# A change to a kernel

A Trainium2 kernel in Tile. Each change is traced through the code before it is run; then its result is given, and at the end why.

## The reference

~~~python
import jax, jax.numpy as jnp
from jax import lax
import numpy as np
D_MODEL = 1024
BATCH = 1
SEQ = 2048
DEPTH = 1
D_MIX = D_MODEL
D_A = D_MIX // 2
D_B = D_MIX - D_A
CHUNK = 128
H_A = 4
HD_A = D_A // H_A
H_B = 4
HD_B = D_B // H_B
CONV_W = 31
D_FF = 4 * D_MODEL
IN_COLS = 2 * D_A + 2 * D_B
EPS = 1e-6
kernel_name = "hybrid_sgu_conformer_conv_block"
def rms_norm(x, g):
    xf = x.astype(jnp.float32)
    y = xf * lax.rsqrt(jnp.mean(xf * xf, axis=-1, keepdims=True) + EPS)
    return (y * g.astype(jnp.float32)).astype(x.dtype)
def layer_norm(x, g, b):
    xf = x.astype(jnp.float32)
    mu = jnp.mean(xf, axis=-1, keepdims=True)
    var = jnp.mean(jnp.square(xf - mu), axis=-1, keepdims=True)
    y = (xf - mu) * lax.rsqrt(var + EPS)
    return (y * g.astype(jnp.float32) + b.astype(jnp.float32)).astype(x.dtype)
def spatial_gating(u_a, v_a, ln_g, ln_b, w_s, b_s):
    bsz, seq, _ = u_a.shape
    u = jax.nn.gelu(u_a, approximate=False)
    v = layer_norm(jax.nn.gelu(v_a, approximate=False), ln_g, ln_b)
    v = v.reshape(bsz, seq // CHUNK, CHUNK, H_A, HD_A)
    mask = jnp.tril(jnp.ones((CHUNK, CHUNK), dtype=w_s.dtype))
    w = w_s * mask[None]
    mixed = jnp.einsum('hts,bcshd->bcthd', w, v)
    mixed = mixed + jnp.transpose(b_s)[None, None, :, :, None]
    return u * mixed.reshape(bsz, seq, D_A)
def conformer_conv(val_b, gate_b, conv_w, conv_b, ln_g, ln_b):
    bsz, seq, _ = val_b.shape
    g = val_b * jax.nn.sigmoid(gate_b)
    c = lax.conv_general_dilated(
        g, conv_w[:, None, :].astype(g.dtype),
        window_strides=(1,), padding=[(CONV_W - 1, 0)],
        dimension_numbers=('NWC', 'WIO', 'NWC'),
        feature_group_count=D_B)
    c = c + conv_b
    c = layer_norm(c.reshape(bsz, seq, H_B, HD_B),
                   ln_g.reshape(H_B, HD_B), ln_b.reshape(H_B, HD_B))
    return jax.nn.silu(c).reshape(bsz, seq, D_B)
def setup_inputs(seed: int = 0) -> dict:
    key = jax.random.key(seed)
    ks = jax.random.split(key, 20)
    f32 = jnp.float32
    nrm = lambda k, shape, scale: jax.random.normal(k, shape, f32) * scale
    return {
        "x": jax.random.normal(ks[0], (BATCH, SEQ, D_MODEL), f32),
        "norm1_g": 1.0 + nrm(ks[1], (DEPTH, D_MODEL), 0.05),
        "w_in": nrm(ks[2], (DEPTH, D_MODEL, IN_COLS), D_MODEL ** -0.5),
        "sgu_ln_g": 1.0 + nrm(ks[3], (DEPTH, D_A), 0.05),
        "sgu_ln_b": nrm(ks[4], (DEPTH, D_A), 0.02),
        "sgu_w": nrm(ks[5], (DEPTH, H_A, CHUNK, CHUNK), CHUNK ** -0.5),
        "sgu_b": 1.0 + nrm(ks[6], (DEPTH, H_A, CHUNK), 0.1),
        "conv_w": nrm(ks[7], (DEPTH, CONV_W, D_B), CONV_W ** -0.5),
        "conv_b": nrm(ks[8], (DEPTH, D_B), 0.02),
        "conv_ln_g": 1.0 + nrm(ks[9], (DEPTH, D_B), 0.05),
        "conv_ln_b": nrm(ks[10], (DEPTH, D_B), 0.02),
        "w_out": nrm(ks[11], (DEPTH, D_MIX, D_MODEL), D_MIX ** -0.5),
        "norm2_g": 1.0 + nrm(ks[12], (DEPTH, D_MODEL), 0.05),
        "w_ff1": nrm(ks[13], (DEPTH, D_MODEL, D_FF), D_MODEL ** -0.5),
        "w_ff2": nrm(ks[14], (DEPTH, D_FF, D_MODEL), D_FF ** -0.5),
        "final_g": 1.0 + nrm(ks[15], (D_MODEL,), 0.05),
    }
def reference(x, norm1_g, w_in, sgu_ln_g, sgu_ln_b, sgu_w, sgu_b, conv_w, conv_b,
              conv_ln_g, conv_ln_b, w_out, norm2_g, w_ff1, w_ff2, final_g):
    for l in range(DEPTH):
        h = rms_norm(x, norm1_g[l])
        proj = jnp.einsum('bsd,dc->bsc', h, w_in[l])
        u_a = proj[..., :D_A]
        v_a = proj[..., D_A:2 * D_A]
        val_b = proj[..., 2 * D_A:2 * D_A + D_B]
        gate_b = proj[..., 2 * D_A + D_B:]
        a_out = spatial_gating(u_a, v_a, sgu_ln_g[l], sgu_ln_b[l], sgu_w[l], sgu_b[l])
        b_out = conformer_conv(val_b, gate_b, conv_w[l], conv_b[l],
                               conv_ln_g[l], conv_ln_b[l])
        mix = jnp.concatenate([a_out, b_out], axis=-1)
        x = x + jnp.einsum('bsc,cd->bsd', mix, w_out[l])
        h = rms_norm(x, norm2_g[l])
        f = jnp.square(jax.nn.relu(jnp.einsum('bsd,df->bsf', h, w_ff1[l])))
        x = x + jnp.einsum('bsf,fd->bsd', f, w_ff2[l])
    return rms_norm(x, final_g)
_drawn_inputs = setup_inputs
def setup_inputs(seed=0):
    import zlib
    import numpy as np
    out = dict(_drawn_inputs(seed))
    spreads = {}
    factors = {'sgu_ln_g': 4.247,
     'sgu_ln_b': 24.792,
     'conv_b': 4.045,
     'conv_ln_b': 7.055,
     'conv_ln_g': 3.636,
     'sgu_b': 2.922}
    for name, (base, spread) in spreads.items():
        noise = np.random.default_rng([zlib.crc32(name.encode()), seed]).standard_normal(out[name].shape)
        drawn = base * np.exp(spread * noise) if base else spread * noise
        out[name] = __import__('jax').numpy.asarray(drawn.astype(out[name].dtype))
    for name, factor in factors.items():
        out[name] = (out[name] * factor).astype(out[name].dtype)
    return out
~~~

## The kernel

This version passes the check below. Lines that stand in the diff are not repeated here, as marked.

~~~python
from contextlib import ExitStack
import concourse.bass as bass
import concourse.tile as tile
from concourse import mybir
from concourse.masks import make_identity
from concourse._compat import with_exitstack
F32 = mybir.dt.float32
F32R = mybir.dt.float32r
BF16 = mybir.dt.bfloat16
AF = mybir.ActivationFunctionType
ALU = mybir.AluOpType
P = 128
D = 1024
S = 2048
NB = 4
TB = 512
KD = D // P
NF = 32
TAPS = 31
HALO = TAPS - 1
EPS = 1e-6
V_G1, V_G2, V_LNG, V_LNB, V_CB, V_CG, V_CBE = 0, 8, 16, 20, 24, 28, 32
V_FG = 36
V_CW = 44
NV = V_CW + 4 * TAPS
# ... lines 26 to 38 stand in the diff
    tc: tile.TileContext,
    x: bass.AP,
    xt: bass.AP,
    w_ct: bass.AP,
    w_v: bass.AP,
    w_o: bass.AP,
    w_1: bass.AP,
    w_2: bass.AP,
    sgu_wt: bass.AP,
    sgu_b: bass.AP,
    vecs: bass.AP,
# ... lines 50 to 55 stand in the diff
    act = ctx.enter_context(tc.tile_pool(name="act", bufs=A_SLOTS))
    resid = ctx.enter_context(tc.tile_pool(name="resid", bufs=8))
    gpool = ctx.enter_context(tc.tile_pool(name="gpool", bufs=G_SLOTS))
    t2 = ctx.enter_context(tc.tile_pool(name="t2", bufs=T_SLOTS))
    small = ctx.enter_context(tc.tile_pool(name="small", bufs=4))
    ps_mm = ctx.enter_context(tc.tile_pool(name="ps_mm", bufs=4, space=bass.MemoryType.PSUM))
    ps_cv = ctx.enter_context(tc.tile_pool(name="ps_cv", bufs=2, space=bass.MemoryType.PSUM))
# ... lines 63 to 72 stand in the diff
    def split(src, hi, lo):
        nc.scalar.copy(hi, src)
        nc.gpsimd.tensor_tensor(lo, src, hi.bitcast(F32), op=ALU.subtract)
# ... lines 76 to 454 stand in the diff
    import numpy as np
    import concourse.bacc as bacc
    from concourse.bass_utils import run_bass_kernel_spmd
    def c(a):
        return np.ascontiguousarray(a)
    xs = np.asarray(x)[0]
    wi, wo = np.asarray(w_in)[0], np.asarray(w_out)[0]
    w1, w2 = np.asarray(w_ff1)[0], np.asarray(w_ff2)[0]
    def cols(a):
        return np.asarray(a)[0].reshape(-1, P).T
    cw = np.asarray(conv_w)[0].reshape(TAPS, 4, P).transpose(2, 1, 0).reshape(P, 4 * TAPS)
    arrays = {
        "x": c(xs),
        "xt": c(xs.reshape(NB, TB, 4, 2, P).transpose(0, 2, 4, 3, 1)),
        "w_ct": c(wi.reshape(KD, P, 16, P).transpose(2, 1, 0, 3)),
        "w_v": c(wi[:, 512:1024].reshape(4, 2, P, 512).transpose(0, 2, 1, 3)),
        "w_o": c(wo.reshape(KD, P, KD, P).transpose(2, 1, 0, 3)),
        "w_1": c(w1.reshape(KD, P, NF, P).transpose(2, 1, 0, 3)),
        "w_2": c(w2.reshape(NF, P, D)),
        "sgu_wt": c(np.asarray(sgu_w)[0].transpose(0, 2, 1)),
        "sgu_b": c(np.asarray(sgu_b)[0]),
        "vecs": c(np.concatenate(
# ... lines 477 to 490 stand in the diff
~~~

## The check

Each version is built for the chip and then run in the instruction-level simulator with its race detector on. The run must end, and the outputs must be finite and agree with the reference within bounds. A version can fail by a data race, a semaphore race, a deadlock, NaN or inf, wrong values, a read of memory that it has not written, or a refusal by the build. The simulator fills memory that was never written with NaN and refuses most reads of bytes that still belong to an earlier tile. Tile gives a tile its slot at its first write; tiles of one tag take their slots in the order in which the code first writes them, while other ready work may be reordered; a deadlock over slots is found when the kernel is built. The race detector takes semaphore waits and drains, with what follows from them, as order. Queue order serves between TensorE's matmuls and transposes, except in the row-tile case below; on another engine it does not order a compute instruction's write after an earlier compute instruction's read, whatever the distance. It also counts as data races, when nothing orders them, two engines on one PSUM bank and 32-partition quadrant, reads included; two matmuls from different row tiles of one tiling mode into one bank and quadrant; and two Pool instructions in which different Q7 cores both read or both write the same 16 partitions, the cores being counted from each operand's start partition. A wait on an engine's compute instruction covers its earlier compute instructions. Most reads of SBUF or PSUM bytes last written under another tensor's name are refused, padding included.

## Change 1, to the kernel above

~~~diff
--- before.py
+++ after.py
@@ -26,13 +26,23 @@
 CH = 2
 W_SLOTS = 10
 R_SLOTS = 2
-A_SLOTS = 22
-G_SLOTS = 6
-T_SLOTS = 9
-AHEAD = 5
-BG = 7
-BG_F = 3
-CONV_LAG = 2
+A_SLOTS = 20
+G_SLOTS = 17
+T_SLOTS = 8
+AHEAD = 3
+LAG = 1.5
+class Clocked:
+    def __init__(self, engine, cost):
+        self.engine, self.cost, self.time = engine, cost, 0.0
+    def __getattr__(self, name):
+        op = getattr(self.engine, name)
+        def call(out, *args, **kwargs):
+            n = 1
+            for d in out.shape[1:]:
+                n *= d
+            self.time += self.cost(n)
+            return op(out, *args, **kwargs)
+        return call
 @with_exitstack
 def hybrid_block_kernel(
     ctx: ExitStack,
@@ -50,6 +60,8 @@
     out: bass.AP,
 ):
     nc = tc.nc
+    dve = Clocked(nc.vector, lambda n: 0.12 + n / 960.0)
+    pe = Clocked(nc.tensor, lambda n: n / 2400.0)
     const = ctx.enter_context(tc.tile_pool(name="const", bufs=1))
     wpool = ctx.enter_context(tc.tile_pool(name="wpool", bufs=W_SLOTS))
     rpool = ctx.enter_context(tc.tile_pool(name="rpool", bufs=R_SLOTS))
@@ -63,10 +75,14 @@
     ps_tp = ctx.enter_context(tc.tile_pool(name="ps_tp", bufs=2, space=bass.MemoryType.PSUM))
     def tmp(name, dtype=F32):
         return t2.tile([P, 512], dtype, tag="tmp", name=name)
+    def held(name):
+        return gpool.tile([P, HALO + TB], F32, tag="g", name=name)[:, :TB]
     def mm_tile(name):
         return ps_mm.tile([P, 512], F32, tag="mm", name=name)
     def tp_tile(name):
         return ps_tp.tile([P, 512], F32, tag="tp", name=name)
+    def tiny(name, n=4):
+        return small.tile([P, n], F32, tag=f"{name}{n}", name=name)
     def act_pair(name):
         return (act.tile([P, 1024], F32R, tag="act", name=f"{name}_hi"),
                 act.tile([P, 1024], F32R, tag="act", name=f"{name}_lo"))
@@ -76,379 +92,440 @@
     def halves(pair):
         return [(pair[0][:, a * 512:a * 512 + 512], pair[1][:, a * 512:a * 512 + 512])
                 for a in range(2)]
-    def mm3(ps, terms):
-        n = len(terms)
-        for i, ((lh, ll), (rh, rl)) in enumerate(terms):
-            nc.tensor.matmul(ps, lh, rh, start=(i == 0), stop=False)
-            nc.tensor.matmul(ps, lh, rl, start=False, stop=False)
-            nc.tensor.matmul(ps, ll, rh, start=False, stop=(i == n - 1))
-    def cut(hl, sl):
+    def mm3(ps, lhs, rhs, start, stop):
+        (lh, ll), (rh, rl) = lhs, rhs
+        pe.matmul(ps, lh, rh, start=start, stop=False)
+        pe.matmul(ps, lh, rl, start=False, stop=False)
+        pe.matmul(ps, ll, rh, start=False, stop=stop)
+    def blk(hl, k):
+        sl = slice(k * P, k * P + P)
         return hl[0][:, sl], hl[1][:, sl]
-    def blk(hl, k):
-        return cut(hl, slice(k * P, k * P + P))
     def col_ap(c):
         return w_ct[c].rearrange("p k c -> p (k c)")
-    stream = []
-    order_g = [c for j in range(4) for c in (12 + j, 8 + j)]
-    def plan_g():
-        stream.extend(col_ap(c) for c in order_g)
-    def plan_v():
-        stream.extend(w_v[kp].rearrange("p a c -> p (a c)") for kp in range(4))
-        stream.extend(col_ap(j) for j in range(4))
-    def plan_o():
-        stream.extend(w_o[d].rearrange("p k c -> p (k c)") for d in range(KD))
-    def plan_f():
-        for c in range(NF // CH):
-            stream.extend(w_1[c * CH + f].rearrange("p k c -> p (k c)") for f in range(CH))
-            stream.extend(w_2[c * CH + f] for f in range(CH))
-    loaded = []
+    stage_weights = {
+        "g": [col_ap(c) for j in range(4) for c in (12 + j, 8 + j)],
+        "v": [w_v[kp].rearrange("p a c -> p (a c)") for kp in range(4)]
+        + [col_ap(j) for j in range(4)],
+        "o": [w_o[d].rearrange("p k c -> p (k c)") for d in range(KD)],
+        "f": [ap for c in range(NF // CH) for ap in
+              [w_1[c * CH + f].rearrange("p k c -> p (k c)") for f in range(CH)]
+              + [w_2[c * CH + f] for f in range(CH)]],
+    }
+    stream = [ap for stage in "vgvgvgovgofoof" for ap in stage_weights[stage]]
+    raws, loaded = [], []
     taken = [0]
+    def load_w(n):
+        while len(raws) < min(n, len(stream)):
+            raw = rpool.tile([P, 1024], F32, tag="raw", name="raw")
+            nc.sync.dma_start(raw, stream[len(raws)])
+            raws.append(raw)
     def prefetch(n):
-        while len(loaded) < min(taken[0] + n, len(stream)):
+        while len(loaded) < min(n, len(stream)):
+            load_w(len(loaded) + 1)
             hi = wpool.tile([P, 1024], F32R, tag="w", name="w_hi")
             lo = wpool.tile([P, 1024], F32R, tag="w", name="w_lo")
-            raw = rpool.tile([P, 1024], F32, tag="raw", name="raw")
-            nc.sync.dma_start(raw, stream[len(loaded)])
-            split(raw, hi, lo)
+            split(raws[len(loaded)], hi, lo)
             loaded.append((hi, lo))
+            load_w(len(loaded) + R_SLOTS - 1)
     def next_w():
-        prefetch(AHEAD)
+        prefetch(taken[0] + 1 + AHEAD)
         taken[0] += 1
         return loaded[taken[0] - 1]
+    vec = const.tile([P, NV], F32, name="vec")
+    nc.sync.dma_start(vec, vecs)
     ident = const.tile([P, P], F32, name="ident")
     make_identity(nc, ident)
     ones = const.tile([P, P], F32, name="ones")
     nc.vector.memset(ones, 1.0)
     nhalf = const.tile([P, 1], F32, name="nhalf")
     nc.vector.memset(nhalf, -0.5)
-    vec = const.tile([P, NV], F32, name="vec")
-    nc.sync.dma_start(vec, vecs)
+    wt = const.tile([P, 4, P], F32, name="wt")
+    cbias = const.tile([P, 4, P], F32, name="cbias")
     def v(off, j):
         return vec[:, off + j:off + j + 1]
-    def rsqrt(dst, src, mul, ve):
-        nc.vector.tensor_scalar(ve, src, mul, EPS, op0=ALU.mult, op1=ALU.add)
-        nc.gpsimd.tensor_tensor(dst, ve, nhalf.to_broadcast(list(dst.shape)), op=ALU.pow)
+    def rsqrt(dst, src, mul):
+        ve = tiny("ve")
+        dve.tensor_scalar(ve, src, mul, EPS, op0=ALU.mult, op1=ALU.add)
+        nc.gpsimd.tensor_tensor(dst, ve, nhalf.to_broadcast([P, 4]), op=ALU.pow)
     waiting, chains, tails = [], [], []
-    def conv_chain(j, g, done):
+    def conv_chain(j, g, dst):
         acc = ps_cv.tile([P, 512], F32, tag="cv", name="acc")
-        cw = V_CW + j * TAPS
-        nc.vector.tensor_scalar(
-            acc, g[:, 0:TB], vec[:, cw:cw + 1], v(V_CB, j), op0=ALU.mult, op1=ALU.add)
-        yield
         c = None
-        for k in range(1, TAPS):
-            if k == TAPS - 1:
-                c = tmp("c")
-            nc.vector.scalar_tensor_tensor(
-                acc if c is None else c, g[:, k:k + TB], vec[:, cw + k:cw + k + 1], acc,
-                op0=ALU.mult, op1=ALU.add)
-            yield
-        tails.append([CONV_LAG, conv_tail(j, c, done)])
-    def conv_tail(j, c, done):
+        for k in range(TAPS):
+            cw = V_CW + j * TAPS + k
+            w = vec[:, cw:cw + 1]
+            if k == 0:
+                dve.tensor_scalar(acc, g[:, 0:TB], w, v(V_CB, j), op0=ALU.mult, op1=ALU.add)
+            else:
+                if k == TAPS - 1:
+                    c = tmp("c")
+                dve.scalar_tensor_tensor(
+                    acc if c is None else c, g[:, k:k + TB], w, acc, op0=ALU.mult, op1=ALU.add)
+            yield
+        tails.append([dve.time + LAG, conv_tail(j, c, dst)])
+    def conv_tail(j, c, dst):
         pt = tp_tile("ct")
         st = small.tile([P, 4, 6], F32, tag="st", name="st")
         mv = small.tile([P, 4, 2], F32, tag="mv", name="mv")
-        rs = small.tile([P, 4], F32, tag="rs", name="rs")
-        ve = small.tile([P, 4], F32, tag="ve", name="ve")
-        ch = tmp("ch")
-        for i in range(4):
-            nc.tensor.transpose(pt[:, i * P:(i + 1) * P], c[:, i * P:(i + 1) * P], ident)
-        for i in range(4):
-            nc.vector.bn_stats(st[:, i, :], pt[:, i * P:(i + 1) * P])
-            nc.vector.bn_aggr(mv[:, i, :], st[:, i, :])
-        rsqrt(rs, mv[:, :, 1], 1.0, ve)
-        for i in range(4):
-            nc.vector.tensor_scalar(
-                ch[:, i * P:(i + 1) * P], pt[:, i * P:(i + 1) * P], mv[:, i, 0:1], rs[:, i:i + 1],
-                op0=ALU.subtract, op1=ALU.mult)
-        yield
+        rs = tiny("rs")
+        for i in range(4):
+            pe.transpose(pt[:, i * P:(i + 1) * P], c[:, i * P:(i + 1) * P], ident)
+        for i in range(4):
+            dve.bn_stats(st[:, i, :], pt[:, i * P:(i + 1) * P])
+        for i in range(4):
+            dve.bn_aggr(mv[:, i, :], st[:, i, :])
+        rsqrt(rs, mv[:, :, 1], 1.0)
+        yield dve.time + 2 * LAG
+        for i in range(4):
+            dve.tensor_scalar(
+                c[:, i * P:(i + 1) * P], pt[:, i * P:(i + 1) * P], mv[:, i, 0:1],
+                rs[:, i:i + 1], op0=ALU.subtract, op1=ALU.mult)
+        yield dve.time + LAG
         pb = tp_tile("cb")
         for i in range(4):
-            nc.tensor.transpose(pb[:, i * P:(i + 1) * P], ch[:, i * P:(i + 1) * P], ident)
-        y = gpool.tile([P, HALO + TB], F32, tag="g", name="y")
-        nc.scalar.activation(y[:, :TB], pb, AF.Silu, scale=v(V_CG, j), bias=v(V_CBE, j))
-        done(j, y[:, :TB])
-    def step(n):
+            pe.transpose(pb[:, i * P:(i + 1) * P], c[:, i * P:(i + 1) * P], ident)
+        y = held("y")
+        nc.scalar.activation(y, pb, AF.Silu, scale=v(V_CG, j), bias=v(V_CBE, j))
+        dst[4 + j] = y
+        yield None
+    def background():
         for t in list(tails):
-            t[0] -= 1
-            if t[0] <= 0:
-                if next(t[1], 0) == 0:
+            if pe.time >= t[0]:
+                t[0] = next(t[1])
+                if t[0] is None:
                     tails.remove(t)
-        for _ in range(n):
+        while dve.time < pe.time:
             while len(chains) < 2 and waiting:
                 chains.append(waiting.pop(0))
             if not chains:
+                dve.time = pe.time
                 return
             ch = chains.pop(0)
             if next(ch, 0) != 0:
                 chains.append(ch)
-    def flush():
-        while waiting or chains or tails:
-            step(BG)
-    def norm1_stats(b):
-        ss = small.tile([P, 4], F32, tag="ss", name="ss1")
-        ve = small.tile([P, 4], F32, tag="ve", name="ve")
-        r1 = small.tile([P, 4], F32, tag="r1", name="r1")
-        for i in range(4):
-            xin = rpool.tile([P, 1024], F32, tag="raw", name="xin")
-            nc.sync.dma_start(xin, x[(4 * b + i) * P:(4 * b + i + 1) * P, :])
+    queue = []
+    def tick(n=2):
+        background()
+        while n and queue:
+            if next(queue[0], 0) == 0:
+                queue.pop(0)
+            else:
+                n -= 1
+    def drain():
+        while queue:
+            if next(queue[0], 0) == 0:
+                queue.pop(0)
+    def norm1(b, r):
+        ss = tiny("ss")
+        xin = []
+        def load(i):
+            xin.append(act.tile([P, 1024], F32, tag="act", name="xin"))
+            nc.sync.dma_start(xin[i], x[(4 * b + i) * P:(4 * b + i + 1) * P, :])
+        load(0)
+        for i in range(4):
+            if i < 3:
+                load(i + 1)
+            yield
             junk = t2.tile([P, 1024], BF16, tag="tmp", name="junk")
-            nc.scalar.activation(junk, xin, AF.Square, accum_out=ss[:, i:i + 1])
-        rsqrt(r1, ss, 1.0 / D, ve)
-        return r1
-    def spread(r):
+            nc.scalar.activation(junk, xin[i], AF.Square, accum_out=ss[:, i:i + 1])
+        rsqrt(r, ss, 1.0 / D)
+    def spread(r, ps):
+        dg = tmp("dg")
+        for i in range(4):
+            dve.tensor_scalar_mul(dg[:, i * P:(i + 1) * P], ident, r[:, i:i + 1])
+        yield
+        pe.matmul(ps, ones, dg, start=True, stop=True)
+    def make_h(b, h):
+        r = tiny("r1")
+        yield from norm1(b, r)
+        yield
         ps = tp_tile("rbc")
-        dg = tmp("dg")
-        for i in range(4):
-            nc.vector.tensor_scalar_mul(dg[:, i * P:(i + 1) * P], ident, r[:, i:i + 1])
-        nc.tensor.matmul(ps, ones, dg, start=True, stop=True)
-        return ps
-    def make_h(b):
-        ps = spread(norm1_stats(b))
-        h = []
+        yield from spread(r, ps)
+        hf = []
+        def load(k):
+            hf.append(tmp("hf"))
+            nc.sync.dma_start(hf[k], xt[b, k // 2, :, k % 2, :])
+        load(0)
+        for k in range(KD):
+            if k < KD - 1:
+                load(k + 1)
+            yield
+            if k % 2 == 0:
+                pair = halves(act_pair("h"))
+            dve.scalar_tensor_tensor(
+                hf[k], hf[k], v(V_G1, k), ps, op0=ALU.mult, op1=ALU.mult)
+            split(hf[k], *pair[k % 2])
+            h.append(pair[k % 2])
+    def split_mix(src, mix):
+        pair = None
+        for k in range(KD):
+            if k % 2 == 0:
+                pair = halves(act_pair("m"))
+            split(src[k], *pair[k % 2])
+            mix.append(pair[k % 2])
+            yield
+    def load_resid(b, xr):
         for kp in range(4):
-            for a, hl in enumerate(halves(act_pair("h"))):
-                hf = tmp("hf")
-                nc.sync.dma_start(hf, xt[b, kp, :, a, :])
-                nc.vector.scalar_tensor_tensor(
-                    hf, hf, v(V_G1, 2 * kp + a), ps, op0=ALU.mult, op1=ALU.mult)
-                split(hf, *hl)
-                h.append(hl)
-        return h
-    def proj_cols(h, name):
+            t = resid.tile([P, 1024], F32, tag="xr", name="xr")
+            tc.keep_in_program_order(
+                nc.sync.dma_start(t, xt[b, kp].rearrange("p a t -> p (a t)")))
+            xr += [t[:, 0:512], t[:, 512:1024]]
+            yield
+    def square_add(acc, src):
+        sq = tmp("sq")
+        nc.scalar.activation(sq, src, AF.Square)
+        if not acc:
+            acc.append(sq)
+        else:
+            nc.gpsimd.tensor_tensor(acc[0], acc[0], sq, op=ALU.add)
+    def rms(acc, ps):
+        yield
+        pc = tp_tile("ssum")
+        for i in range(4):
+            pe.matmul(pc[:, i:i + 1], acc[0][:, i * P:(i + 1) * P], ones[:, 0:1],
+                      start=True, stop=True)
+        r = tiny("r1")
+        rsqrt(r, pc[:, 0:4], 1.0 / D)
+        yield
+        yield from spread(r, ps)
+    def make_h2(xr, acc, ht):
+        ps = tp_tile("rbc2")
+        yield from rms(acc, ps)
+        for k in range(KD):
+            yield
+            if k % 2 == 0:
+                pair = halves(act_pair("h2"))
+            hf = tmp("hf")
+            dve.scalar_tensor_tensor(hf, xr[k], v(V_G2, k), ps, op0=ALU.mult, op1=ALU.mult)
+            split(hf, *pair[k % 2])
+            ht.append(pair[k % 2])
+    def finish(b, xr, acc):
+        ps = tp_tile("rbc3")
+        yield from rms(acc, ps)
+        for kp in range(4):
+            yield
+            o = act.tile([P, 1024], F32, tag="act", name="o")
+            for a in range(2):
+                dve.scalar_tensor_tensor(
+                    o[:, a * 512:a * 512 + 512], xr[2 * kp + a], v(V_FG, 2 * kp + a), ps,
+                    op0=ALU.mult, op1=ALU.mult)
+            nc.sync.dma_start(out[b, kp].rearrange("p a t -> p (a t)"), o)
+    def columns(h, name):
         w = next_w()
         ps = mm_tile(name)
-        mm3(ps, [(blk(w, k), h[k]) for k in range(KD)])
+        for k in range(KD):
+            mm3(ps, blk(w, k), h[k], k == 0, k == KD - 1)
         return ps
-    prev = [None] * 4
-    def stage_g(b, h, done):
+    halo = [None] * 4
+    def stage_g(b, h, dst, late, r_rows=None):
         for j in range(4):
-            pg = proj_cols(h, "pg")
+            pg = columns(h, "pg")
             sg = tmp("sg")
-            nc.scalar.activation(sg, pg, AF.Sigmoid)
-            step(BG)
-            pv = proj_cols(h, "pv")
+            if r_rows is None:
+                nc.scalar.activation(sg, pg, AF.Sigmoid)
+            else:
+                dve.tensor_tensor(sg, pg, r_rows, op=ALU.mult)
+                nc.scalar.activation(sg, sg, AF.Sigmoid)
+                nc.gpsimd.tensor_tensor(sg, sg, r_rows, op=ALU.mult)
+            if late:
+                late.pop()()
+            tick()
+            pv = columns(h, "pv")
             g = gpool.tile([P, HALO + TB], F32, tag="g", name="g")
             if b == 0:
                 nc.gpsimd.memset(g[:, :HALO], 0.0)
             else:
-                nc.gpsimd.tensor_copy(g[:, :HALO], prev[j])
-            nc.vector.tensor_tensor(g[:, HALO:], pv, sg, op=ALU.mult)
+                nc.gpsimd.tensor_copy(g[:, :HALO], halo[j])
+            dve.tensor_tensor(g[:, HALO:], pv, sg, op=ALU.mult)
             if b < NB - 1:
-                prev[j] = small.tile([P, HALO], F32, tag="halo", name="halo", bufs=8)
-                nc.gpsimd.tensor_copy(prev[j], g[:, TB:])
-            waiting.append(conv_chain(j, g, done))
-            step(BG)
-    written = set()
-    def new_mix():
-        return [None] * KD
-    def mix_part(mix, first):
-        for kp in range(2):
-            mix[first + 2 * kp:first + 2 * kp + 2] = halves(act_pair("m"))
-    def stage_v(b, h, mix):
+                halo[j] = small.tile([P, HALO], F32, tag="halo", name="halo", bufs=5)
+                nc.gpsimd.tensor_copy(halo[j], g[:, TB:])
+            waiting.append(conv_chain(j, g, dst))
+            tick()
+    def stage_v(b, h, dst, r=None):
         ps = [mm_tile("pvv") for _ in range(4)]
         for kp in range(4):
             w = halves(next_w())
             for i in range(4):
                 for a in range(2):
                     k = 2 * kp + a
-                    (lh, ll), (rh, rl) = cut(h[k], slice(i * P, i * P + P)), w[a]
-                    nc.tensor.matmul(ps[i], lh, rh, start=(k == 0), stop=False)
-                    nc.tensor.matmul(ps[i], lh, rl, start=False, stop=False)
-                    nc.tensor.matmul(ps[i], ll, rh, start=False, stop=(k == KD - 1))
-            step(BG)
-        vh = []
-        for i in range(4):
-            gv = tmp("gv")
-            nc.scalar.activation(gv, ps[i], AF.Gelu)
+                    mm3(ps[i], blk(h[k], i), w[a], k == 0, k == KD - 1)
+            tick()
+        mv = small.tile([P, 4, 2], F32, tag="mv", name="vmv")
+        rs = tiny("rs")
+        gv = []
+        for i in range(4):
+            gv.append(tmp("gv"))
+            nc.scalar.activation(
+                gv[i], ps[i], AF.Gelu, scale=1.0 if r is None else r[:, i:i + 1])
             st = small.tile([P, 6], F32, tag="vst", name="vst")
-            mv = small.tile([P, 2], F32, tag="vmv", name="vmv")
-            rs = small.tile([P, 1], F32, tag="vrs", name="vrs")
-            ve = small.tile([P, 1], F32, tag="vve", name="vve")
-            nc.vector.bn_stats(st, gv)
-            nc.vector.bn_aggr(mv, st)
-            rsqrt(rs, mv[:, 1:2], 1.0, ve)
-            vn = tmp("vn")
-            nc.vector.tensor_scalar(
-                vn, gv, mv[:, 0:1], rs, op0=ALU.subtract, op1=ALU.mult)
-            vh.append(vn)
-        mix_part(mix, 0)
-        late = []
+            dve.bn_stats(st, gv[i])
+            dve.bn_aggr(mv[:, i, :], st)
+        rsqrt(rs, mv[:, :, 1], 1.0)
+        r_rows = None
+        if r is not None:
+            pr = tp_tile("rbc")
+            for _ in spread(r, pr):
+                pass
+            r_rows = held("r_rows")
+            dve.tensor_copy(r_rows, pr)
         def gate(j, u):
             pm = tp_tile("sgu")
             for i in range(4):
-                nc.tensor.matmul(
-                    pm[:, i * P:(i + 1) * P], vh[i][:, j * P:(j + 1) * P], wt[:, j, :],
+                pe.matmul(
+                    pm[:, i * P:(i + 1) * P], gv[i][:, j * P:(j + 1) * P], wt[:, j, :],
                     start=True, stop=True)
             pm3 = pm.rearrange("p (c t) -> p c t", t=P)
-            nc.vector.scalar_tensor_tensor(
+            dve.scalar_tensor_tensor(
                 pm3, pm3, v(V_LNG, j), cbias[:, j:j + 1, :].to_broadcast([P, 4, P]),
                 op0=ALU.mult, op1=ALU.add)
-            nc.vector.tensor_tensor(u, pm, u, op=ALU.mult)
-            split(u, *mix[j])
+            dve.tensor_tensor(u, pm, u, op=ALU.mult)
+            dst[j] = u
+        late = []
         for j in range(4):
-            pu = proj_cols(h, "pu")
-            u = tmp("u")
-            nc.scalar.activation(u, pu, AF.Gelu)
-            if late:
+            pu = columns(h, "pu")
+            u = held("u")
+            if r_rows is not None:
+                dve.tensor_tensor(u, pu, r_rows, op=ALU.mult)
+            nc.scalar.activation(u, pu if r_rows is None else u, AF.Gelu)
+            if j == 0:
+                for i in range(4):
+                    dve.tensor_scalar(
+                        gv[i], gv[i], mv[:, i, 0:1], rs[:, i:i + 1],
+                        op0=ALU.subtract, op1=ALU.mult)
+            else:
                 gate(*late.pop())
             late.append((j, u))
-            step(BG)
-        return lambda: gate(*late.pop())
-    def put_mix(mix):
-        def done(j, y):
-            written.add((id(mix), 4 + j))
-            split(y, *mix[4 + j])
-        return done
-    def rms_begin():
-        return {"acc": None, "sq": None}
-    def rms_add(state, src):
-        sq = tmp("sq")
-        nc.scalar.activation(sq, src, AF.Square)
-        if state["acc"] is None:
-            state["acc"] = sq
-        else:
-            nc.gpsimd.tensor_tensor(state["acc"], state["acc"], sq, op=ALU.add)
-    def rms_end(state):
-        ps = tp_tile("ssum")
-        for i in range(4):
-            nc.tensor.matmul(ps[:, i:i + 1], state["acc"][:, i * P:(i + 1) * P], ones[:, 0:1],
-                             start=True, stop=True)
-        ve = small.tile([P, 4], F32, tag="ve", name="ve")
-        r = small.tile([P, 4], F32, tag="r1", name="r")
-        rsqrt(r, ps[:, 0:4], 1.0 / D, ve)
-        return spread(r)
-    def load_resid(b):
-        xr = []
-        for kp in range(4):
-            t = resid.tile([P, 1024], F32, tag="xr", name="xr")
-            nc.sync.dma_start(t, xt[b, kp].rearrange("p a t -> p (a t)"))
-            xr += [t[:, 0:512], t[:, 512:1024]]
-        return xr
-    def stage_o(b, mix, xr):
-        while any((id(mix), 4 + j) not in written for j in range(4)):
-            step(BG)
-        sums = rms_begin()
+            tick()
+        return [lambda: gate(*late.pop())], r_rows
+    def stage_o(mix, xr, acc, n=2):
         for d in range(KD):
-            w = next_w()
-            ps = mm_tile("po")
-            mm3(ps, [(blk(w, k), mix[k]) for k in range(KD)])
-            nc.vector.tensor_tensor(xr[d], ps, xr[d], op=ALU.add)
-            rms_add(sums, xr[d])
-            step(BG)
-        return sums
-    def stage_h(xr, sums):
-        rb = rms_end(sums)
-        ht = []
-        for kp in range(4):
-            for a, hl in enumerate(halves(act_pair("h2"))):
-                k = 2 * kp + a
-                hf = tmp("hf")
-                nc.vector.scalar_tensor_tensor(
-                    hf, xr[k], v(V_G2, k), rb, op0=ALU.mult, op1=ALU.mult)
-                split(hf, *hl)
-                ht.append(hl)
-        return ht
-    def stage_f(half, xrs, hts):
+            ps = columns(mix, "po")
+            dve.tensor_tensor(xr[d], ps, xr[d], op=ALU.add)
+            square_add(acc, xr[d])
+            tick(n)
+    def stage_f(half, xrs, hts, before_last):
         nchunk = NF // CH
-        sums = [rms_begin(), rms_begin()]
+        accs = [[], []]
+        def up(w1, t, n=2):
+            fk = []
+            for f in range(CH):
+                if f % 2 == 0:
+                    pair = halves(act_pair("f"))
+                ps = mm_tile("pf")
+                for k in range(KD):
+                    mm3(ps, blk(w1[f], k), hts[t][k], k == 0, k == KD - 1)
+                r = tmp("r")
+                nc.scalar.activation(r, ps, AF.Relu)
+                dve.scalar_tensor_tensor(r, ps, 0.0, r, op0=ALU.max, op1=ALU.mult)
+                split(r, *pair[f % 2])
+                fk.append(pair[f % 2])
+                tick(n)
+            return fk
+        def down(w2, t, fk, n=2, last=False):
+            for d in range(KD):
+                ps = mm_tile("py")
+                for f in range(CH):
+                    mm3(ps, blk(w2[f], d), fk[f], f == 0, f == CH - 1)
+                dve.tensor_tensor(xrs[t][d], ps, xrs[t][d], op=ALU.add)
+                if last:
+                    square_add(accs[t], xrs[t][d])
+                if d % 4 == 3:
+                    tick(n)
         for c in range(nchunk):
+            last = c == nchunk - 1
             w1 = [next_w() for _ in range(CH)]
-            ft = []
+            if c == 0:
+                f0 = up(w1, 0, 4)
+                w2 = [next_w() for _ in range(CH)]
+                down(w2, 0, f0, 4)
+                drain()
+                down(w2, 1, up(w1, 1))
+                continue
+            fks = [up(w1, t) for t in range(2)]
+            w2 = [next_w() for _ in range(CH)]
+            if last:
+                before_last()
             for t in range(2):
-                fk = []
-                pairs = [hl for _ in range(CH // 2) for hl in halves(act_pair("f"))]
-                for f in range(CH):
-                    ps = mm_tile("pf")
-                    mm3(ps, [(blk(w1[f], k), hts[t][k]) for k in range(KD)])
-                    r = tmp("r")
-                    nc.scalar.activation(r, ps, AF.Relu)
-                    hl = pairs[f]
-                    nc.vector.scalar_tensor_tensor(r, ps, 0.0, r, op0=ALU.max, op1=ALU.mult)
-                    split(r, *hl)
-                    fk.append(hl)
-                    step(BG_F)
-                ft.append(fk)
-            w2 = [next_w() for _ in range(CH)]
-            for t in range(2):
-                for d in range(KD):
-                    ps = mm_tile("py")
-                    mm3(ps, [(blk(w2[f], d), ft[t][f]) for f in range(CH)])
-                    nc.vector.tensor_tensor(xrs[t][d], ps, xrs[t][d], op=ALU.add)
-                    if c == nchunk - 1:
-                        rms_add(sums[t], xrs[t][d])
-                    if d % 4 == 3:
-                        step(BG_F)
-                if c == nchunk - 1:
-                    finish(2 * half + t, xrs[t], sums[t])
-    def finish(b, xr, sums):
-        rb = rms_end(sums)
-        for k in range(KD):
-            nc.vector.scalar_tensor_tensor(
-                xr[k], xr[k], v(V_FG, k), rb, op0=ALU.mult, op1=ALU.mult)
-            nc.sync.dma_start(out[k * P:(k + 1) * P, b * TB:(b + 1) * TB], xr[k])
-    plan_g(); plan_v(); plan_g(); plan_o(); plan_v(); plan_g(); plan_o(); plan_f()
-    plan_v(); plan_g(); plan_o(); plan_v(); plan_o(); plan_f()
-    hs = {0: make_h(0)}
-    prefetch(3)
-    wt = const.tile([P, 4, P], F32, name="wt")
+                down(w2, t, fks[t], 6 if last else 2, last)
+                if last:
+                    queue.append(finish(2 * half + t, xrs[t], accs[t]))
+    h = [[] for _ in range(NB)]
+    h2 = [[] for _ in range(NB)]
+    parts = [[None] * KD for _ in range(NB)]
+    mix = [[] for _ in range(NB)]
+    xr = [[] for _ in range(NB)]
+    acc = [[] for _ in range(NB)]
+    xk = []
+    for kp in range(4):
+        load_w(min(kp + 1, R_SLOTS))
+        xk.append(act.tile([P, 1024], F32, tag="act", name="xk"))
+        nc.sync.dma_start(xk[kp], xt[0, kp].rearrange("p a t -> p (a t)"))
+    r0 = tiny("r1")
+    stats = norm1(0, r0)
+    next(stats)
     nc.sync.dma_start(wt, sgu_wt.rearrange("h s t -> s h t"))
+    nc.sync.dma_start(cbias, sgu_b.unsqueeze(0).to_broadcast([P, 4, P]))
     nc.gpsimd.affine_select(
         out=wt, in_=wt, pattern=[[0, 4], [1, P]], compare_op=ALU.is_ge, fill=0.0,
         base=0, channel_multiplier=-1)
-    cbias = const.tile([P, 4, P], F32, name="cbias")
-    nc.sync.dma_start(cbias, sgu_b.unsqueeze(0).to_broadcast([P, 4, P]))
-    for j in range(4):
-        ps = tp_tile("rowsum")
-        nc.tensor.matmul(ps[:, :P], ones, wt[:, j, :], start=True, stop=True)
-        nc.vector.scalar_tensor_tensor(
-            cbias[:, j, :], ps[:, :P], v(V_LNB, j), cbias[:, j, :], op0=ALU.mult, op1=ALU.add)
-    mix = [new_mix() for _ in range(NB)]
-    xr = [None] * NB
-    sums = [None] * NB
-    kept = {}
-    def with_part(b):
-        def done(j, y):
-            if mix[b][4] is None:
-                mix_part(mix[b], 4)
-            put_mix(mix[b])(j, y)
-        return done
-    def keep(j, y):
-        kept[j] = y
-    stage_g(0, hs[0], with_part(0))
-    hs[1] = make_h(1)
-    fin = stage_v(0, hs[0], mix[0])
-    stage_g(1, hs[1], with_part(1))
-    fin()
-    xr[0] = load_resid(0)
-    sums[0] = stage_o(0, mix[0], xr[0])
-    hs[2] = make_h(2)
-    fin = stage_v(1, hs[1], mix[1])
-    stage_g(2, hs[2], keep)
-    fin()
-    h2a = stage_h(xr[0], sums[0])
-    xr[1] = load_resid(1)
-    sums[1] = stage_o(1, mix[1], xr[1])
-    h2b = stage_h(xr[1], sums[1])
-    stage_f(0, xr[0:2], [h2a, h2b])
-    hs[2] = make_h(2)
-    fin = stage_v(2, hs[2], mix[2])
-    hs[3] = make_h(3)
-    stage_g(3, hs[3], with_part(3))
-    fin()
-    mix_part(mix[2], 4)
-    for j in range(4):
-        put_mix(mix[2])(j, kept[j])
-    xr[2] = load_resid(2)
-    sums[2] = stage_o(2, mix[2], xr[2])
-    fin = stage_v(3, hs[3], mix[3])
-    h2a = stage_h(xr[2], sums[2])
-    fin()
-    flush()
-    xr[3] = load_resid(3)
-    sums[3] = stage_o(3, mix[3], xr[3])
-    h2b = stage_h(xr[3], sums[3])
-    stage_f(1, xr[2:4], [h2a, h2b])
+    for kp in range(4):
+        prefetch(kp + 1)
+        for a, hl in enumerate(halves(act_pair("h"))):
+            xa = xk[kp][:, a * 512:a * 512 + 512]
+            g1 = v(V_G1, 2 * kp + a)
+            nc.scalar.activation(hl[0], xa, AF.Copy, scale=g1)
+            dve.scalar_tensor_tensor(
+                hl[1], xa, g1, hl[0].bitcast(F32), op0=ALU.mult, op1=ALU.subtract)
+            h[0].append(hl)
+    queue.append(stats)
+    def make_cbias():
+        for j in range(4):
+            ps = tp_tile("rowsum")
+            pe.matmul(ps[:, :P], ones, wt[:, j, :], start=True, stop=True)
+            dve.scalar_tensor_tensor(
+                cbias[:, j, :], ps[:, :P], v(V_LNB, j), cbias[:, j, :], op0=ALU.mult, op1=ALU.add)
+            yield
+    queue.append(make_cbias())
+    late, r_rows = stage_v(0, h[0], parts[0], r0)
+    queue.append(make_h(1, h[1]))
+    stage_g(0, h[0], parts[0], late, r_rows)
+    drain()
+    late, _ = stage_v(1, h[1], parts[1])
+    queue.append(make_h(2, h[2]))
+    stage_g(1, h[1], parts[1], late)
+    drain()
+    late, _ = stage_v(2, h[2], parts[2])
+    queue.append(split_mix(parts[0], mix[0]))
+    queue.append(load_resid(0, xr[0]))
+    stage_g(2, h[2], parts[2], late)
+    drain()
+    queue.append(make_h(3, h[3]))
+    stage_o(mix[0], xr[0], acc[0])
+    drain()
+    queue.append(make_h2(xr[0], acc[0], h2[0]))
+    late, _ = stage_v(3, h[3], parts[3])
+    queue.append(split_mix(parts[1], mix[1]))
+    queue.append(load_resid(1, xr[1]))
+    stage_g(3, h[3], parts[3], late)
+    drain()
+    stage_o(mix[1], xr[1], acc[1])
+    queue.append(make_h2(xr[1], acc[1], h2[1]))
+    def to_second_half():
+        queue.append(split_mix(parts[2], mix[2]))
+    stage_f(0, xr[0:2], h2[0:2], to_second_half)
+    for _ in load_resid(2, xr[2]):
+        pass
+    queue.append(load_resid(3, xr[3]))
+    queue.append(split_mix(parts[3], mix[3]))
+    stage_o(mix[2], xr[2], acc[2], 3)
+    drain()
+    queue.append(make_h2(xr[2], acc[2], h2[2]))
+    stage_o(mix[3], xr[3], acc[3])
+    drain()
+    queue.append(make_h2(xr[3], acc[3], h2[3]))
+    stage_f(1, xr[2:4], h2[2:4], lambda: None)
+    drain()
 _INS = ["x", "xt", "w_ct", "w_v", "w_o", "w_1", "w_2", "sgu_wt", "sgu_b", "vecs"]
 def kernel(x, norm1_g, w_in, sgu_ln_g, sgu_ln_b, sgu_w, sgu_b, conv_w, conv_b,
            conv_ln_g, conv_ln_b, w_out, norm2_g, w_ff1, w_ff2, final_g):
@@ -477,14 +554,16 @@
             [cols(a) for a in (norm1_g, norm2_g, sgu_ln_g, sgu_ln_b, conv_b, conv_ln_g, conv_ln_b)]
             + [np.asarray(final_g).reshape(-1, P).T, cw], axis=1)),
     }
-    nc = bacc.Bacc("TRN2", target_bir_lowering=False, num_devices=1)
+    nc = bacc.Bacc("TRN2", target_bir_lowering=False, num_devices=1,
+                   dynamic_dma_scratch_size=1024)
     args, ins = [], {}
     for name in _INS:
         a = arrays[name]
         ins[f"in_{name}"] = a
         args.append(nc.dram_tensor(f"in_{name}", a.shape, mybir.dt.from_np(a.dtype), kind="ExternalInput").ap())
-    o = nc.dram_tensor("out_0", (D, S), F32, kind="ExternalOutput").ap()
-    with tile.TileContext(nc) as tc:
+    o = nc.dram_tensor("out_0", (NB, 4, P, 2, TB), F32, kind="ExternalOutput").ap()
+    with tile.TileContext(nc, schedule_with_timeline_sim=True) as tc:
         hybrid_block_kernel(tc, *args, o)
     r = run_bass_kernel_spmd(nc, [ins], core_ids=[0])
-    return c(r.results[0]["out_0"].T).reshape(1, S, D)
+    y = r.results[0]["out_0"].transpose(0, 4, 1, 3, 2)
+    return c(y).reshape(1, S, D)
~~~

### Trace

1. Hunks in order.
   - Constants: `A_SLOTS` 22→20, `G_SLOTS` 6→17, `T_SLOTS` 9→8, `AHEAD` 3, and a `Clocked` proxy.
   - `dve`/`pe` proxies, `held` (tag "g"), `tiny` (tags "ve4", "rs4", "ss4", "r14").
   - Weight stream rewritten: raws load ahead of the splits.
   - Conv chains and tails are paced by modelled time, and `c` is reused in place.
   - Generators in `queue`: `stats`, `make_cbias`, `make_h`, `split_mix`, `load_resid`, `make_h2`, `finish`.
   - Block 0 skips pre-normalisation and applies `r0`/`r_rows` later.
   - `halo` has bufs 5, the stage order changes, and `out` becomes (NB,4,P,2,TB).
   - DMA scratch is 1024 bytes, with timeline scheduling.

2. Space, in bytes per partition.
   - const: 672+512+512+32+2048+2048 = 5824.
   - wpool 40960, rpool 8192, act 20·4096 = 81920, resid 32768.
   - gpool 17·2176 (2168 padded) = 36992. t2 8·2048 = 16384.
   - small: ve, rs, ss, r1, mv, vst at 128 each = 768, st 384, halo 640: 1792.
   - Total 224832. 224 KiB is 229376; less the 1024 scratch named by the new argument it is about 228,200, so it fits by about 3,400. No printed DMA is issued from Pool. PSUM is 4+2+2 = 8 banks.

3. Proxy. `call(out, *args)` reads `out.shape`. Every `dve.`/`pe.` call passes its output first and positionally, and `engine`, `cost`, `time` are real attributes. Closed.

4. Block 0 arithmetic. `h[0]` is x·g1, unscaled.
   - The hi half is `AF.Copy, scale=g1`. The lo half is `(xa*g1) - hi`, in SBUF on VectorE. The Trainium skill's ScalarE page allows a per-partition pointer scale. Whether the builder takes one with Copy is on no printed line.
   - V: tokens lie on partitions, so `scale=r[:, i:i + 1]` is right.
   - u: `pu*r_rows`, then Gelu in place. Gate: sigmoid(pg·r)·r times pv equals val·sigmoid. `r_rows` is ones.T @ diag(r), copied out of PSUM.

5. Is `r0` written before Gelu reads it? `next(stats)` stops at i=0. `stage_v` ticks four times with two steps each, 8 in all. Stats takes 3 yields and then ends without using a step; `make_cbias` takes the next 4. So `r0` and `cbias` are both emitted before the Gelu and the gates.

6. Are `parts[b][4..7]` set when `split_mix` reaches them? A `None` would break the build. With V, G and O at about 41 µs of PE each, 31·4·0.653 ≈ 81 µs of taps per block, plus about 10 of tails:
   - From G0's start, conv progress is roughly 26 after G0, 60 after V1, 92 after G1, 126 after V2. Block 0's 91 ends inside V2; `split_mix(0)` is queued after V2.
   - Then 164 after G2, 194 after O0, 223 after V3. Block 1's 182 ends late in O0. A tail's three steps take three or four ticks of 5 µs, so y arrives early in V3; k=4 is read at G3's third tick.
   - Blocks 2 and 3 finish before the end of the long F0.
   The margin is moderate but positive.

7. Tag "g", 17 slots. During V2 parts[0] hold 8, u1 4, g1 4: 16, u2[0] is the 17th. Does u2[1] deadlock? It needs a parts[0] slot freed by `split_mix(0)`, traced later, which needs 8 act slots. Act then holds only h[2]'s 8 once h[1] is released, and the splits depend on nothing in u2. Other ready work may go first, so no cycle.

8. The tighter case is V3 and G3. Act: h3 8, h2[0] 8, leaving 4 for mix[1]: two pairs, which consume u1 and free four g slots.
   - g then holds y1 4, u2 4, block 2's g or y 4, u3 4: 16. One is left for g3[0].
   - g3[1] waits for y1, whose splits wait for h3's act slots, whose release needs G3's matmuls. Is that a circle? The pv banks are held only until their `g` write: pv1, pv2, pv3 occupy three of four "mm" banks while pg2 and pg3 rotate through the fourth, released by Sigmoid. Every h3 matmul can finish, so h3 frees, mix[1] completes and y1 frees.
   - "tmp": sg1–sg3 are 3 and c at most about 2, with gv released by the gate at j=0: below 8.

9. Tag "tp", 2 slots. `rbc` stays live across `make_h` yields while ct and cb rotate through the other. ct's last reads precede cb and write into the already allocated `c`. The queue runs one generator at a time, and `ssum` is written before `rbc2`. A cb waiting for y's g slot behind u3[1] ends through step 8's splits, which need hf and rbc2: gv 4, two c and two hf make exactly 8 tmp, and an hf frees when split. No cycle.

10. Other act moments. Start: xk 4, xin 2, h[0] 8, two more xin: at most 16. `make_h(1)`: 8+8 plus rotating xin. O0: mix[0] 8, h3 8, xin 4: exactly 20. F0: 16 for h2[0] and h2[1], four left for f pairs, two per `up` with CH = 2. `before_last` queues mix[2], whose eight tiles draw on slots that the final up and down release, and those matmuls need no mix.

11. Resid, 8 slots. `load_resid(2)` is traced before `finish(0)` has read xr[0]. Could its DMA block? `tc.keep_in_program_order` may hold later SP DMAs behind it. `finish(0)` needs only xr[0], accs and up to 4 `o` tiles from act, where h2 is free by then, so its reads do not wait for an SP transfer. xr[0] frees, the load proceeds, the stores follow. `load_resid(3)` is queued after both finishes.

12. Weights. Ten slots are five pairs, four held at most per F chunk. Prefetched later pairs wait for released ones. raw rotates over 2, each split emitted before its successor's load. `stage_weights` in "vgvgvgovgofoof" matches the call order V0 G0 V1 G1 V2 G2 O0 V3 G3 O1 F O O F.

13. Races. All new cross-engine pairs pass through Tile tiles, the in-place `c` (PE read, VectorE write, PE read) and `u` (VectorE, ScalarE, VectorE) among them; halo is a Tile tile too (5 slots, four live plus one, read before its replacement). Pool operands all start at partition 0. PSUM readers use tracked tiles. `held` tails are never read. `y.transpose(0, 4, 1, 3, 2)` gives d = 256·kp+128·a+p, as stored.

14. Weighing. The riskiest new access is the g/act/mm chain of step 8; it closes because pv1–pv3 leave one bank for pg. Next are the background margin of step 6 and the Copy scale of step 4. No certain failure was found. The forecast is a pass.

Verdict before the run: it passes the check (chance of passing: 77 in 100).

### Result

The version passed the check.

## Why change 1 passed

A near version gave wrong values:

~~~text
output 0 (1, 2048, 1024): relative error 2.191e-02 (under 2e-2 is asked for); farthest at (0, 374, 677): -0.5381898283958435 for -1.0713943243026733
~~~

From that version to this one (the hunks that bear on the fault; 5 others are left out):

~~~diff
--- before.py
+++ after.py
@@ -480,10 +480,13 @@
             h[0].append(hl)
     queue.append(stats)
+    def make_cbias():
+        for j in range(4):
+            ps = tp_tile("rowsum")
+            pe.matmul(ps[:, :P], ones, wt[:, j, :], start=True, stop=True)
+            dve.scalar_tensor_tensor(
+                cbias[:, j, :], ps[:, :P], v(V_LNB, j), cbias[:, j, :], op0=ALU.mult, op1=ALU.add)
+            yield
+    queue.append(make_cbias())
     late, r_rows = stage_v(0, h[0], parts[0], r0)
-    for j in range(4):
-        ps = tp_tile("rowsum")
-        pe.matmul(ps[:, :P], ones, wt[:, j, :], start=True, stop=True)
-        dve.scalar_tensor_tensor(
-            cbias[:, j, :], ps[:, :P], v(V_LNB, j), cbias[:, j, :], op0=ALU.mult, op1=ALU.add)
     queue.append(make_h(1, h[1]))
     stage_g(0, h[0], parts[0], late, r_rows)
~~~

The easiest break is the order in which `cbias` is completed and read. Its DMA brings only `sgu_b`; the loop over `rowsum` adds `v(V_LNB, j)` times the row sums of `wt`. `gate` reads it, and `stage_v` itself calls gates 0, 1 and 2 at trips j=1, 2, 3; only gate 3 is left in `late` for `stage_g`.

The near version ran that loop after `stage_v(0, ...)` returned. Tile keeps dependences in the order traced, so block 0's first three gates read plain `sgu_b`: finite and race-free, but short one term. The message fits: 2.191e-02 just misses the bound and the worst token, 374, lies in block 0 (0 to 511). Later blocks read the finished tile. The fault of gates 0 to 2 follows from the code; the run names no tile.

Here `queue.append(make_cbias())` stands before `stage_v`. The four `tick()` calls of the `kp` loop in `stage_v` offer 8 steps: stats yields 3 more times, `make_cbias` 4, and the eighth goes unused, because `make_cbias` then finishes and leaves the queue empty. All four writes are traced before the first gate. In the kernel before change 1 the loop stood ahead of the first `stage_g`. The deciding rule comes from the code: program order fixes which value a read gets.

On a chip. No chip run of this version is shown, and a pass in the simulator leaves that open.

The trace in hindsight. The forecast was right. Step 5 decided it: its count of 3 stats yields and 4 `make_cbias` yields within 8 steps holds, though step 14 ranked other places as riskier.

Step 11 is false in "load_resid(2) is traced before `finish(0)` has read xr[0]": `finish(0)` yields 7 times, and `down` for t=1 offers two ticks of 6, with `split_mix(parts[2])` already finished in t=0's 12 steps, so `finish(0)` is fully traced first.

Step 12 is loose in "each split emitted before its successor's load": raws 0 and 1 are both loaded before the first split, though each split does come before the load that takes over its slot.

The pass settles step 4's doubt about a pointer scale with Copy for build and simulator, the margin of step 6, which rested on estimates of timing, and the slot cycles of steps 7 to 9.

To carry over. When setup of a shared tile moves into or past a stage driven by generators, count the steps each `tick()` really gives and confirm that the last write is traced before the first read, including reads made inside the called stage.
